# A change to a kernel

A Trainium2 kernel in raw Bass. Each change is traced through the code before it is run; then its result is given, and at the end why.

## The inputs

From the reference program:

~~~python
D_MODEL = 1024
BATCH = 1
SEQ = 256
DEPTH = 1
GRID_W = 64
CTX_LEN = 256
HEAD_DIM = 64
A_HEADS = 4
A_KV_HEADS = 2
A_WIDTH = A_HEADS * HEAD_DIM
A_KV_WIDTH = A_KV_HEADS * HEAD_DIM
HY_WIDTH = 256
HY_ORDER = 2
HY_IN = (HY_ORDER + 1) * HY_WIDTH
HY_BANDS = 16
HY_EMB_DIM = 1 + 2 * HY_BANDS
HY_HIDDEN = 64
HY_FILTER_CH = 2 * HY_ORDER * HY_WIDTH
HY_FAST_DECAY = 0.3
HY_SLOW_DECAY = 1.5
HY_TARGET = 1e-2
D_HEADS = 4
D_VALUE_DIM = 2 * HEAD_DIM
D_WIDTH = D_HEADS * D_VALUE_DIM
D_QK_WIDTH = D_HEADS * 2 * HEAD_DIM
MIX_WIDTH = A_WIDTH + HY_WIDTH + D_WIDTH
IN_SPLITS = (A_WIDTH, A_WIDTH + A_KV_WIDTH, A_WIDTH + 2 * A_KV_WIDTH, A_WIDTH + 2 * A_KV_WIDTH + HY_IN, A_WIDTH + 2 * A_KV_WIDTH + HY_IN + D_QK_WIDTH, A_WIDTH + 2 * A_KV_WIDTH + HY_IN + 2 * D_QK_WIDTH)
IN_WIDTH = A_WIDTH + 2 * A_KV_WIDTH + HY_IN + 2 * D_QK_WIDTH + D_WIDTH
D_FF = 2816
ROPE_THETA = 10000.0
Q_BLOCK = 128
EPS = 1e-6
DEPTH_2 = 2
HEAD_DIM_2 = D_MODEL // 16
SB_HEADS = 6
def setup_inputs(seed=0):
    out = dict(first_inputs(seed))
    for name, value in second_inputs(seed + 1).items():
        if name != "x":
            out[name + "_2"] = value
    return out
def setup_inputs(seed=0):
    import zlib
    import numpy as np
    out = dict(_drawn_inputs(seed))
    spreads = {}
    factors = {'norm1_g': 7.772,
     'norm2_g': 6.061,
     'qn_a': 8.0,
     'kn_a': 8.0,
     'qn_d': 8.0,
     'kn_d': 8.0,
     'lam_q1': 7.451,
     'lam_k1': 8.0,
     'lam_q2': 7.361,
     'lam_k2': 8.0,
     'hy_conv_b': 4.648,
     'hy_fb3': 5.408,
     'hy_freq': 8.0,
     'g_out': 6.52,
     'ffn_conv_b': 8.0,
     'sb_qn_g_2': 8.0,
     'sb_kn_g_2': 8.0,
     'ml_conv_b_2': 4.542,
     'ml_i_b_2': 64.0,
     'sg_vn_g_2': 64.0,
     'sg_b_2': 64.0,
     'out_g_2': 14.049,
     'norm2_g_2': 28.017}
    for name, (base, spread) in spreads.items():
        noise = np.random.default_rng([zlib.crc32(name.encode()), seed]).standard_normal(out[name].shape)
        drawn = base * np.exp(spread * noise) if base else spread * noise
        out[name] = jnp.asarray(drawn.astype(out[name].dtype))
    for name, factor in factors.items():
        out[name] = (out[name] * factor).astype(out[name].dtype)
    return out
~~~

## The kernel

This version passes the check below. Parts that the changes do not touch are left out, as marked.

~~~python
import math
from contextlib import ExitStack
import numpy as np
import concourse.bass as bass
from concourse import mybir
ALU = mybir.AluOpType
ACT = mybir.ActivationFunctionType
F32 = mybir.dt.float32
U32 = mybir.dt.uint32
AX = mybir.AxisListType
P = 128
D = 1024
KC = D // P
T = 256
# ... lines 15 to 24 left out
HY = 256
# ... lines 26 to 29 left out
LAYERS = 2
# ... lines 31 to 36 left out
PH = 8
NK = 128
TOPK = 16
EXPERTS = NK * NK
NSEL = PH * TOPK
WSLOTS = 3
WSIZE = 4096
ROW_TOKENS = 96
TD = T - ROW_TOKENS
GTOK = P // PH
RGROUPS = ROW_TOKENS // GTOK
ROWS = RGROUPS * TOPK
RING = 8
VALUE_LEAD = 8
XTILES = EXPERTS // P
XQ = XTILES // 4
# ... lines 53 to 59 stand in the diff
POOL_ROWS, SUM_LAG = 12, 9
DOTS_BEFORE, DOTS_NUM = 18, 4
EXP_AFTER, SELECT_AFTER = 20, 22
LOWER, UPPER = (0, 1, 2, 3), (4, 5, 6, 7)
# ... lines 64 to 68 left out
COUNTS = dict.fromkeys((
    "gate_in", "y2_done", "sbk_squared", "sbk_mean", "sbk_rooted", "sbk_ready",
    "ml_conv", "ml_exp", "gate_ln", "gate_lf", "gate_a", "m_ready", "ml_d", "ml_w", "ml_v", "expm", "sg_squared",
    "sg_v", "o_exp", "ws_masked", "best_sub", "best_exp", "gate_ready", "w_first"), 1)
COUNTS.update(dict.fromkeys(("sb_wexp", "sb_spm", "sb_w", "ml_d0", "ml_p"), 6))
# ... lines 74 to 80 stand in the diff
_at = 0
for _name, _n in [("bmod", 48), ("n1g", 8), ("n2g", 8), ("hcw", 18), ("hcb", 6), ("gout", 8),
                  ("fcw", 66), ("fcb", 22), ("fb1", 1), ("fb2", 1), ("freq", 1)]:
    C1[_name] = _at
# ... lines 85 to 95 left out
        self.full, self.free = full, free
# ... lines 97 to 104 left out
    def wait_full(self, eng, name):
        bank, n = self.where[name]
        eng.wait_ge(self.full[bank], n + 1)
    def wait_read(self, eng, name):
        bank, n = self.where[name]
        eng.wait_ge(self.free[bank], n + 1)
# ... lines 111 to 121 left out
def build(nc, ins, out):
    ctx = ExitStack()
    with ctx:
# ... lines 125 to 131 left out
        jobs = Jobs(psum_full, psum_free)
        XT = sb("XT", [P, KC, T])
        HT = sb("HT", [P, KC, T])
        arena = sb("arena", [P, ARENA])
        WR = arena[:, 0:WSLOTS * WSIZE].rearrange("p (n c) -> p n c", n=WSLOTS)
        SQF = arena[:, WSLOTS * WSIZE:MAIN]
# ... lines 138 to 140 left out
        def const(n):
            c_at[0] += n
            return KON[:, c_at[0] - n:c_at[0]]
        IDENT, ONES, NONES, LE, LT, NGE = (const(P) for _ in range(6))
        EROW = const(MLH * P)
        COS = const(TB * 32).rearrange("p (b d) -> p b d", b=TB)
        SIN = const(TB * 32).rearrange("p (b d) -> p b d", b=TB)
# ... lines 148 to 153 stand in the diff
        base = sb("base", [P, 1])
        a_at = [MAIN]
        def take(*shape):
            n = int(np.prod(shape))
            v = arena[:, a_at[0]:a_at[0] + n]
            a_at[0] += n
            assert a_at[0] <= ARENA, a_at[0]
            if len(shape) == 2:
                v = v.rearrange("p (a b) -> p a b", a=shape[0])
            if len(shape) == 3:
                v = v.rearrange("p (a b c) -> p a b c", a=shape[0], b=shape[1])
            return v
# ... lines 166 to 199 left out
        Y = view(cc_at, TB, D)
        QT = view(cc_at + 2048, 6, T)
        GAIN = view(kt_at, A_COLS)
        FW3 = view(pr_at, D)
        DECAY = view(pr_at + D, TB, HY)
        ABSH = view(kf_at, TB, 2, 512)
        UT = view(FH_at, 6, T)
        U = view(FH_at + 2048, TB, 768)
        AC = view(cc_at + 4096, 2, 512)
# ... lines 209 to 221 left out
        Y2 = take(TB, D)
# ... lines 223 to 225 left out
        WA = view(wa_at, XTILES, TD)
        QP = view(wa_at, 16, T)
        XG = view(wa_at + 16 * T, KC, T)
        a_at[0] = wa_at + 48 * TD
        SC = take(TB, 16 * NK)
        CAND = take(4, 256)
        SV = take(TB, 256)
        SI = take(TB, 256)
        SIF = take(TB, 256)
# ... lines 235 to 241 stand in the diff
        XNG = take(2, D)
        oh_at = a_at[0]
        OH = take(4, BATCH, P)
        SELT = take(3, T)
        YP = [view(oh_at, D), view(oh_at + D, D), XNG[:, 0, :], XNG[:, 1, :]]
        RC = small[:, 80:82]
        EG, GG, ACTV = (small[:, n * ROWS:(n + 1) * ROWS] for n in range(3))
# ... lines 249 to 254 left out
            "heads_rooted", "heads_ready", "score_max", "probs_mixed", "yf_ready", "y_squared", "y_mean",
            "y_rooted", "y_ready", "conv_a", "gelu_a", "gated")}
        LAYER_NAMES = (
            "columns_in", "layer_params_in", "keys_in", "gate_in", "sb_wexp", "y2_done", "l_squared", "l_added", "l_rooted",
# ... lines 259 to 265 stand in the diff
        now = [0]
        gathered = [sem(f"gathered{j}") for j in range(RING)]
        tick, out_written = sem("tick"), sem("out_written")
        def s(name):
            return S1[name] if name in S1 else S2[name]
        def since(name):
            return now[0] * COUNTS.get(name, 0)
# ... lines 273 to 278 left out
        ctx.enter_context(nc.allow_non_contiguous_dma("layouts"))
        block = ctx.enter_context(nc.Block())
        loads, first_tile = [], []
        ITEMS = [("A", b, h) for b in range(TB) for h in range(4)] + \
# ... lines 283 to 290 stand in the diff
            return SQF[:, 3072 + (t % 2) * 512:3584 + (t % 2) * 512] if t >= MODS_BEFORE_ATTENTION else \
                view(kt_at + A_COLS, 1024)[:, (t % 2) * 512:(t % 2 + 1) * 512]
        def item_parts(i):
            kind, b, h = ITEMS[i]
# ... lines 295 to 297 left out
        def mixes_before(i):
            return sum(ITEMS[n][0] == "D" for n in range(i))
        def bc(ap, *shape):
            return ap.broadcast_to(list(shape))
# ... lines 302 to 304 left out
        PAIRS = TB * PH
        @block.tensor
        def _(pe):
# ... lines 308 to 310 left out
            def begin(name, banks=range(8)):
                bank = banks[turn.get(tuple(banks), 0) % len(banks)]
                turn[tuple(banks)] = turn.get(tuple(banks), 0) + 1
                jobs.place(name, bank)
                n = jobs.where[name][1]
                if n:
                    pe.wait_ge(psum_free[bank], n)
                return psum[bank]
            def end(mm, name):
                mm.then_inc(psum_full[jobs.where[name][0]], 1)
                while used_up:
                    used_up.pop()["last"] = (psum_full[jobs.where[name][0]], jobs.where[name][1] + 1)
            def weights(src, width):
                n = len(loads)
                if callable(src):
                    src = src(now[0])
                tile = {"src": src, "width": width, "n": n, "last": None}
# ... lines 328 to 332 left out
            def mm(o, a, b, start, stop):
                return pe.matmul(o, a, b, start=start, stop=stop, skip_group_check=True)
# ... lines 335 to 375 left out
            def transposes(name, parts, rows=P, banks=range(8)):
                ps = begin(name, banks)
                for j, part in enumerate(parts):
                    last = pe.transpose(ps[0:rows, j * P:(j + 1) * P], part, IDENT)
                end(last, name)
# ... lines 381 to 617 left out
            for layer in range(LAYERS):
# ... lines 619 to 737 left out
                pe.wait_ge(s("y2_ready"), since("y2_ready") + 1)
# ... lines 739 to 746 left out
                for g in range(4):
                    if g == 2:
                        pe.wait_ge(s("y2_ready"), since("y2_ready") + 2)
# ... lines 750 to 754 left out
                for g in range(4):
                    if g % 2 == 1:
                        used_up.append(out_tiles[g // 2][0])
                    close_job(f"lo{g}", out_tiles[g // 2][1], HT, [g % 2 * 256, g % 2 * 256 + P], range(4))
                pe.wait_ge(s("keys_in"), since("keys_in") + 16)
                def sub_scores(t, b):
                    jobs.wait_read(pe, f"pq{2 * t + 1}")
                    name = f"sc{b}{t}"
                    ps = begin(name)
# ... lines 764 to 766 left out
                    end(last, name)
# ... lines 768 to 783 left out
                pe.wait_ge(s("l_normed"), since("l_normed") + 4)
                def expert_scores(q):
                    tile, w = weights(lambda layer: ins["peer_ut_2"][bass.ds(layer * (XQ * P) + q * P, P), :], WSIZE)
                    w = w.rearrange("p (k n) -> p k n", k=KC)
                    for a in range(2):
                        if a == 1:
                            used_up.append(tile)
                        ps = begin(f"u{2 * q + a}", LOWER)
                        for x in range(2):
                            c = (2 * a + x) * P
                            for k in range(KC):
# ... lines 795 to 804 stand in the diff
                        own = slice(b * NSEL, (b + 1) * NSEL)
                        transposes(f"sel{b}", [x[:, own] for x in (BI, BJ, GATE)], banks=UPPER)
                def gate_tiles(n):
                    pe.wait_ge(s("onehot"), since("onehot") + n + 1)
                    if n >= len(UPPER):
                        pe.wait_ge(s("g_stored"), since("g_stored") + n - len(UPPER) + 1)
                    ps = begin(f"g{n}", UPPER)
                    for x in range(BATCH):
                        last = mm(ps[:, x * P:(x + 1) * P], OH[:, 2 * (n % 2) + 1, x, :], OH[:, 2 * (n % 2), x, :], True, True)
                    end(last, f"g{n}")
                def expert_values(q):
# ... lines 816 to 818 left out
                    for a in range(4):
# ... lines 820 to 822 left out
                        for m in range(KC):
                            last = mm(psum[4 + m // 2][:, (m % 2) * T:(m % 2) * T + TD], w[:, a, m * P:(m + 1) * P],
                                      WA[:, i, :], i == 0 and m % 2 == 0, False)
                    last.then_inc(s("v_used"), 1)
                    tile["last"] = (s("v_used"), since("v_used") + q + 1)
                def row_values(g):
                    pe.wait_ge(s("yp_ready"), since("yp_ready") + g + 1)
                    for m in range(KC):
                        c = (m % 2) * T + TD + g * GTOK
                        last = mm(psum[4 + m // 2][:, c:c + GTOK], YP[g % 4][:, m * P:(m + 1) * P], SELG,
                                  False, g == RGROUPS - 1)
                        if g == RGROUPS - 1 and m % 2 == 1:
# ... lines 835 to 843 stand in the diff
                for n, bank in enumerate(UPPER):
                    jobs.place(f"y{n}", bank)
                    pe.wait_ge(psum_free[bank], jobs.where[f"y{n}"][1])
                due = [(g + 1) * XQ // RGROUPS + 2 for g in range(RGROUPS - 1)]
                for q in range(XQ):
                    expert_values(q)
                    if q in due:
                        row_values(due.index(q))
                row_values(RGROUPS - 1)
# ... lines 853 to 857 left out
        def _(act):
# ... lines 859 to 864 left out
            def copy_out(name, dst, src):
                jobs.wait_full(act, name)
                act.activation(dst, src, ACT.Copy).then_inc(psum_free[jobs.where[name][0]], 1)
            def bank(name):
                return psum[jobs.where[name][0]]
            def free(name):
                return psum_free[jobs.where[name][0]]
            act.wait_ge(s("params_in"), 32)
            act.activation(CE[:, :, :], CS[:, :, :], ACT.Exp, scale=-1.0).then_inc(s("silu_exp"), 1)
            def modulation_row(t):
# ... lines 875 to 877 left out
                act.activation(mod_rows(t), bank(f"modr{t}")[:, :], ACT.Copy).then_inc(free(f"modr{t}"), 1)
# ... lines 879 to 940 left out
            for g in range(3):
                jobs.wait_full(act, f"ut{g}")
                act.activation(U[:, :, g * 256:(g + 1) * 256],
                               bank(f"ut{g}")[:, :].rearrange("p (b c) -> p b c", b=TB),
                               ACT.Copy).then_inc(free(f"ut{g}"), 1)
# ... lines 946 to 984 left out
            act.activation(y_squares[:, :, 512:D], Y[:, :, 512:D], ACT.Square).then_inc(s("y_squared"), 1)
# ... lines 986 to 1000 left out
            for layer in range(LAYERS):
# ... lines 1002 to 1079 left out
                root("y2_rooted", y2_stats[:, :, SBH:16], lambda: act.wait_ge(s("y2_mean"), since("y2_mean") + 1))
# ... lines 1081 to 1089 left out
                act.activation(y2_stats[:, :, 0:SBH], y2_stats[:, :, 0:SBH], ACT.Sqrt).then_inc(s("y2_rooted"), 1)
# ... lines 1091 to 1102 left out
                for t in range(4):
                    for j in range(2):
                        m = 2 * t + j
                        copy_out(f"pq{m}", QP[:, 2 * m:2 * m + 2, :],
# ... lines 1107 to 1113 left out
                def row_activations(g):
                    act.wait_ge(s("row_summed"), since("row_summed") + POOL_ROWS)
                    act.wait_ge(s("rows_used"), since("rows_used") + (g + 1) * TOPK - POOL_ROWS)
                    own = ACTV[:, g * TOPK:(g + 1) * TOPK]
                    act.activation(own, own, ACT.Gelu_apprx_tanh).then_inc(s("row_acts"), 1)
                def expert_activations(m):
                    ps = bank(f"u{m}")[:, 0:2 * TD].rearrange("p (i t) -> p i t", i=2)
# ... lines 1121 to 1124 left out
                    if done < TD:
                        last = act.activation(WA[:, 2 * m:2 * m + 2, done:TD], ps[:, :, done:TD],
                                              ACT.Gelu_apprx_tanh)
                    last.then_inc(s("acts_in") if done else free(f"u{m}"), 1)
                def gate_onehots(n):
                    act.wait_ge(s("onehot_raw"), since("onehot_raw") + n + 1)
                    for x in range(BATCH):
                        at = n * BATCH + x
                        rows = OH[:, 2 * (n % 2), x, :]
                        last = act.activation(rows, rows, ACT.Copy, scale=SELT[:, 2, at:at + 1])
                    last.then_inc(s("onehot"), 1)
                def gates_out(n):
                    jobs.wait_full(act, f"g{n}")
                    i = 2 * pairs_before(n)
                    act.activation(
# ... lines 1140 to 1154 stand in the diff
                        act.wait_ge(s("best_sub"), since("best_sub") + 1)
                        act.activation(GATE, GATE, ACT.Exp).then_inc(s("best_exp"), 1)
                    if m == SELECT_AFTER + 1:
                        for b in range(TB):
                            copy_out(f"sel{b}", SELT[:, :, b * P:(b + 1) * P],
# ... lines 1160 to 1162 left out
                        act.wait_ge(s("gate_moved"), layer * 32 + 16)
# ... lines 1164 to 1167 left out
                for g in range(RGROUPS):
                    row_activations(g)
                act.wait_ge(s("row_acts"), since("row_acts") + RGROUPS)
            for g in range(4):
                copy_out(f"xo{g}", Y2[:, :, g * 256:(g + 1) * 256],
                         bank(f"xo{g}")[:, :].rearrange("p (b c) -> p b c", b=TB))
        @block.vector
        def _(dve):
            begin_block()
            steps = Steps(dve, steps_dve)
            def bank(name):
                return psum[jobs.where[name][0]]
            def free(name):
                return psum_free[jobs.where[name][0]]
            def reading(name):
                jobs.wait_full(dve, name)
                return bank(name)
# ... lines 1185 to 1188 left out
            def mean_square(name, slot):
                ps = reading(name)
                dve.tensor_scalar(rstd[:, slot, :], ps[:, 0:T], 1.0 / D, EPS, ALU.mult, ALU.add
# ... lines 1192 to 1199 left out
            def lambda_dots():
# ... lines 1201 to 1203 left out
                dve.tensor_reduce(lam[:, 0:2], HTMP[:, 0:2, 0:HD], AX.X, ALU.add).then_inc(s("lam_dots"), 1)
# ... lines 1205 to 1390 left out
            def gate_tokens(order):
                for b in range(TB):
                    name = f"yi{order}{b}"
                    ps = reading(name)
                    dst = U[:, b, 0:HY] if order == 0 else Y[:, b, 256:512]
# ... lines 1396 to 1402 left out
            for i in range(len(ITEMS) + 1):
# ... lines 1404 to 1418 left out
                if i == 10:
# ... lines 1420 to 1423 left out
                    dve.sem_inc(s("y_done"), 1)
# ... lines 1425 to 1435 left out
            dve.sem_inc(s("y_done"), 1)
# ... lines 1437 to 1458 left out
            def conv_gate(f):
# ... lines 1460 to 1462 left out
                for j in range(2):
                    c = 2 * f + j
                    a, src = AC[:, f % 2, j * T:(j + 1) * T], ps[:, j * T:(j + 1) * T]
# ... lines 1466 to 1474 left out
                dve.sem_inc(s("conv_a"), 1)
            def gate(f):
# ... lines 1477 to 1481 left out
                dve.sem_inc(free(f"fv{f}"), 1)
# ... lines 1483 to 1501 left out
            for layer in range(LAYERS):
# ... lines 1503 to 1510 left out
                def inverse_columns(n):
# ... lines 1512 to 1515 left out
                    dve.sem_inc(s("column_ready"), 1)
# ... lines 1517 to 1526 left out
                for c in range(6):
                    name = f"mq{c}"
                    src = SQF[:, 2048 + c % 2 * T:2048 + (c % 2 + 1) * T]
                    dve.tensor_tensor(src, reading(name)[:, 0:T], rstd[:, 0, :], ALU.mult).then_inc(free(name), 1)
# ... lines 1531 to 1541 left out
                dve.sem_inc(s("ml_conv"), 1)
# ... lines 1543 to 1559 left out
                dve.tensor_copy(BC, ps[:, 0:12].rearrange("p (b h) -> p b h", b=TB)).then_inc(free("bc"), 1)
                jobs.wait_read(dve, "bc")
# ... lines 1562 to 1586 left out
                dve.sem_inc(s("ml_d"), 1)
# ... lines 1588 to 1647 left out
                dve.sem_inc(s("y2_done"), 1)
# ... lines 1649 to 1670 left out
                def normalise(part):
                    steps(dve.reciprocal(st[:, :, part], st[:, :, part]))
                    dve.tensor_tensor(y[:, :, part, :], y[:, :, part, :],
                                      bc(st[:, :, part].unsqueeze(3), P, TB, part.stop - part.start, HD),
                                      ALU.mult).then_inc(s("y2_ready"), 1)
                dve.wait_ge(s("y2_rooted"), since("y2_rooted") + 1)
# ... lines 1677 to 1681 left out
                dve.wait_ge(s("y2_rooted"), since("y2_rooted") + 2)
# ... lines 1683 to 1694 left out
                for g in range(4):
                    dve.tensor_tensor(HT[:, 2 * g:2 * g + 2, :], XG[:, 2 * g:2 * g + 2, :],
                                      bc(rstd[:, 0, :].unsqueeze(1), P, 2, T), ALU.mult
                                      ).then_inc(s("l_normed"), 1)
# ... lines 1699 to 1717 left out
                def choose(b, t):
                    jobs.wait_read(dve, f"sc{b}{t}")
                    top16([(SC[:, b, n * NK:(n + 1) * NK], SV[:, b, n * TOPK:(n + 1) * TOPK],
                            SI[:, b, n * TOPK:(n + 1) * TOPK]) for n in range(4 * t, 4 * t + 4)])
                    wide = (P, 2, TOPK, TOPK)
                    at = b * NSEL + t * 2 * TOPK
                    own, subs = slice(at, at + 2 * TOPK), slice(t * 4 * TOPK, (t + 1) * 4 * TOPK)
                    h0 = 2 * (t % 2)
                    sv, sif = (x[:, b, subs].rearrange("p (h c k) -> p h c k", c=2, k=TOPK) for x in (SV, SIF))
                    steps.later(dve.tensor_copy(SIF[:, b, subs], SI[:, b, subs].bitcast(U32)))
                    steps(dve.tensor_tensor(
                        CAND[:, h0:h0 + 2, :].rearrange("p h (a b) -> p h a b", a=TOPK),
                        bc(sv[:, :, 0, :].unsqueeze(3), *wide), bc(sv[:, :, 1, :].unsqueeze(2), *wide), ALU.add))
                    top16([(CAND[:, h0 + h, :], BV[:, at + h * TOPK:at + (h + 1) * TOPK],
                            BP[:, at + h * TOPK:at + (h + 1) * TOPK]) for h in range(2)])
                    ranks, numbers = (BA[:, own], BB[:, own]), (BI[:, own], BJ[:, own])
                    steps.later(dve.tensor_scalar(ranks[0].bitcast(U32), BP[:, own].bitcast(U32), 4, None,
                                                  ALU.logical_shift_right))
                    steps(dve.tensor_scalar(ranks[1].bitcast(U32), BP[:, own].bitcast(U32), 15, None,
                                            ALU.bitwise_and))
                    steps.later(dve.tensor_copy(ranks[0], ranks[0].bitcast(U32)))
                    steps(dve.tensor_copy(ranks[1], ranks[1].bitcast(U32)))
                    eqs, prods = ([x[:, 2 * n:2 * n + 2, :].rearrange("p h (k a) -> p h k a", k=TOPK)
                                   for n in range(2)] for x in (EQ, PROD))
                    found = [steps.later(dve.tensor_tensor(
                        eq, bc(rank.rearrange("p (h k) -> p h k", k=TOPK).unsqueeze(3), *wide),
                        bc(IOTA[:, 0:TOPK].unsqueeze(1).unsqueeze(1), *wide), ALU.is_equal)) for eq, rank in zip(eqs, ranks)]
                    picked = []
                    for half in range(2):
                        steps.wait(found[half])
                        picked.append(steps.later(dve.tensor_tensor(
                            prods[half], eqs[half], bc(sif[:, :, half, :].unsqueeze(2), *wide), ALU.mult)))
                    for half in range(2):
                        steps.wait(picked[half])
                        done = steps.later(dve.tensor_reduce(
                            numbers[half].rearrange("p (h k) -> p h k", k=TOPK), prods[half], AX.X, ALU.add))
                    steps.wait(done)
# ... lines 1755 to 1767 stand in the diff
                                                 accum_out=ACTV[:, n:n + 1]).then_inc(s("rows_used"), 1)
                def onehots(n):
                    if n >= 2:
                        jobs.wait_full(dve, f"g{n - 2}")
                    at = n * BATCH
                    dve.tensor_tensor(OH[:, 2 * (n % 2):2 * (n % 2) + 2, :, :],
                                      bc(SELT[:, 0:2, at:at + BATCH].unsqueeze(3), P, 2, BATCH, P),
                                      bc(IOTA.unsqueeze(1).unsqueeze(1), P, 2, BATCH, P), ALU.is_equal
                                      ).then_inc(s("onehot_raw"), 1)
                def gate_first(n):
# ... lines 1778 to 1783 left out
                    ps = reading(f"g{n}")
# ... lines 1785 to 1788 left out
                def gate_second(m):
# ... lines 1790 to 1792 left out
                    ps = reading(f"u{m}")[:, 0:2 * TD].rearrange("p (i t) -> p i t", i=2)
                    w = WA[:, 2 * m:2 * m + 2, 0:done]
                    dve.tensor_tensor(w, ps[:, :, 0:done], w, ALU.mult).then_inc(free(f"u{m}"), 1)
                def row_sums(first, count):
                    for n in range(first, first + count):
                        g, m = n // TOPK, ROWS + n
                        j = m % RING
                        y, w = YP[g % 4], ACTV[:, n:n + 1]
                        if n % TOPK == 0 and g >= 4:
                            dve.wait_ge(s("yp_used"), since("yp_used") + g - 3)
                        dve.wait_ge(gathered[j], layer * slot_uses(j) + (m // RING + 1) * 16)
                        if n % TOPK == 0:
                            dve.tensor_scalar(y, GR[j], w, None, ALU.mult).then_inc(s("rows_used"), 1)
                        else:
                            dve.scalar_tensor_tensor(y, GR[j], w, y, ALU.mult, ALU.add).then_inc(s("rows_used"), 1)
# ... lines 1808 to 1816 stand in the diff
                dve.tensor_tensor(gt, bv, bc(bv[:, :, 0:1], P, PAIRS, TOPK), ALU.subtract
                                  ).then_inc(s("best_sub"), 1)
                steps(dve.tensor_scalar(base[:, :], base[:, :], float(EXPERTS), None, ALU.add))
                row_dots(POOL_ROWS, 2)
                dve.wait_ge(s("best_exp"), since("best_exp") + 1)
                steps(dve.tensor_reduce(BP[:, 0:PAIRS], gt, AX.X, ALU.add))
                steps(dve.reciprocal(BP[:, 0:PAIRS], BP[:, 0:PAIRS]))
                dve.tensor_tensor(gt, gt, bc(BP[:, 0:PAIRS].unsqueeze(2), P, PAIRS, TOPK), ALU.mult
                                  ).then_inc(s("gate_ready"), 1)
                row_dots(POOL_ROWS + 2, DOTS_BEFORE - POOL_ROWS - 2)
# ... lines 1827 to 1831 left out
                for m in range(FIRST_GATED, PAIRS_U):
                    if gated_before(m):
                        gate_second(m)
                    for n in range(gated_before(m), gated_before(m + 1)):
# ... lines 1836 to 1838 left out
                        if n == GBATCHES - 1:
                            for last in range(GBATCHES - 4, GBATCHES):
                                jobs.wait_read(dve, f"g{last}")
                            dve.sem_inc(s("w_first"), 1)
                    upto = min(ROWS, DOTS_BEFORE + (m + 1 - FIRST_GATED) * DOTS_NUM // 2)
                    row_dots(dots, upto - dots)
                    dots = upto
                row_dots(dots, ROWS - dots)
                dve.wait_ge(s("gate_moved"), layer * 32 + 32)
                for g in range(RGROUPS):
                    own = slice(g * TOPK, (g + 1) * TOPK)
                    dve.wait_ge(s("row_acts"), since("row_acts") + g + 1)
                    steps(dve.tensor_tensor(ACTV[:, own], ACTV[:, own], GG[:, own], ALU.mult))
                    row_sums(g * TOPK, TOPK)
                for g in range(4):
                    ps = reading(f"y{g}")
# ... lines 1855 to 1860 left out
        @block.gpsimd
        def _(pool):
            begin_block()
            def slot_uses(j):
# ... lines 1865 to 1881 stand in the diff
                        n = m % ROWS
                        j = m % RING
                        if RING <= m < RING + POOL_ROWS:
                            pool.wait_ge(s("row_summed"), since("row_summed") + m - RING + 1)
                        elif m >= RING:
# ... lines 1887 to 1894 stand in the diff
                def add_squares(n):
                    two = SQ[:, 0, 0:2, :]
                    for g in (1, 2, 3):
                        pool.wait_ge(s("l_squared"), since("l_squared") + 4 * n + g + 1)
                        if g > 1:
                            pool.wait_ge(s("l_added"), since("l_added") + 3 * n + g - 1)
                        pool.tensor_tensor(two, two, SQ[:, 0, 2 * g:2 * g + 2, :], ALU.add
# ... lines 1902 to 1919 stand in the diff
                    pool.wait_ge(gathered[j], layer * slot_uses(j) + (n // RING + 1) * 16)
# ... lines 1921 to 1927 stand in the diff
                    if n >= 2:
                        gathers("peer_u_2", RING + n - 2, 1)
# ... lines 1930 to 1938 stand in the diff
        def _(sp):
            begin_block()
            def load(dst, src, name):
                sp.dma_start(dst, src).then_inc(s(name), 16)
            def stream(tile, before, src):
# ... lines 1944 to 1946 left out
                dst = WR[:, n % WSLOTS, 0:tile["width"]]
                if len(src.shape) == 3:
                    dst = dst.rearrange("p (a d) -> p a d", a=src.shape[1])
                sp.dma_start(dst, src).then_inc(weights_in[n % WSLOTS], 16)
            load(CS[:, :, :], ins["c"], "params_in")
            load(CP[:, :], ins["cols_1"], "params_in")
            for n, tile in enumerate(loads):
                stream(tile, loads[n - WSLOTS], tile["src"])
# ... lines 1955 to 1985 left out
            rows = out.rearrange("a (b p) d -> p (a b) d", p=P)
            for g in range(4):
                jobs.wait_read(sp, f"xo{g}")
                sp.dma_start(rows[:, :, g * 256:(g + 1) * 256], Y2[:, :, g * 256:(g + 1) * 256]
                             ).then_inc(out_written, 16)
            sp.wait_ge(out_written, 64)
def _tiles(w, width):
    k, n = w.shape
    return np.ascontiguousarray(w.reshape(k // P, P, n // width, width).transpose(2, 1, 0, 3)).reshape(
        n // width, P, (k // P) * width)
def _strip(w, cuts):
    return np.concatenate([_tiles(w[:, a:a + n], n)[0] for a, n in cuts], axis=1)
def _columns(v):
    v = np.asarray(v)
    return np.ascontiguousarray(v.reshape(-1, P).T)
def _pad(v):
    return np.concatenate([v.reshape(-1, 1), np.zeros((P - v.size, 1), v.dtype)])
def _constants():
    f = np.float32
    i = np.arange(P)
    le = (i[:, None] <= i[None, :]).astype(f)
    lt = (i[:, None] < i[None, :]).astype(f)
    nge = -(i[:, None] >= i[None, :]).astype(f)
    erow = np.zeros((P, MLH, P), f)
    for h in range(MLH):
        erow[h, h] = 1.0
    n_freq = HD // 4
    inv = (10000.0 ** (-np.arange(n_freq, dtype=f) / f(n_freq))).astype(f)
# ... lines 2014 to 2019 stand in the diff
    pos = t.astype(np.float64)
    tt = (pos / (T - 1))[:, None]
    w = 2.0 * math.pi * pos[:, None] / T
    bands = np.linspace(1e-4, 15, 16)
# ... lines 2024 to 2030 stand in the diff
    split = lambda m: m.reshape(TB, P, T).transpose(1, 0, 2)
    dft = np.stack([split(np.cos(th)), split(np.sin(th)), split(np.cos(th).T / T), split(np.sin(th).T / T)],
                   axis=1).astype(f)
    return consts, np.ascontiguousarray(decay), np.ascontiguousarray(dft)
def kernel(**inputs):
    import concourse.bacc as bacc
    from concourse.bass_utils import run_bass_kernel_spmd
    a = {k: np.asarray(v) for k, v in inputs.items()}
    cat = np.concatenate
    consts, decay, dft = _constants()
    channel = lambda x: np.ascontiguousarray(x[0].T.reshape(KC, P, T).transpose(1, 0, 2))
    w_in = a["w_in"][0]
    w_in = cat([w_in[:, 0:256], w_in[:, 1280:1792], w_in[:, 256:384], w_in[:, 1792:2304], w_in[:, 384:512],
                w_in[:, 2304:2816], w_in[:, 512:1280]], axis=1)
    w_up = a["w_up"][0]
    w_up = cat([w_up[:, 0:FF].reshape(D, FC // 2, 256), w_up[:, FF:].reshape(D, FC // 2, 256)], axis=2)
    w_down = a["w_down"][0].reshape(FC // 2, 2, P, D).transpose(0, 2, 1, 3).reshape(FC // 2, P, 2 * D)
    rep = lambda v, n: np.tile(v[0], n)
    gains = cat([rep(a["qn_a"], 4), rep(a["qn_d"], 8), rep(a["kn_a"], 2), rep(a["kn_d"], 8)])
    rows = cat([a["lam_q1"][0], a["lam_k1"][0], a["lam_q2"][0], a["lam_k2"][0], a["hy_bias"][0].reshape(-1)])
    every = lambda v: np.ascontiguousarray(np.broadcast_to(v, (P, v.shape[-1])))
    cols_1 = cat([_columns(a["b_mod"][0]), _columns(a["norm1_g"][0]), _columns(a["norm2_g"][0]),
                  _columns(a["hy_conv_w"][0]), _columns(a["hy_conv_b"][0]), _columns(a["g_out"][0]),
                  _columns(a["ffn_conv_w"][0]), _columns(a["ffn_conv_b"][0]),
                  _pad(a["hy_fb1"][0]), _pad(a["hy_fb2"][0]), _pad(a["hy_freq"][0])], axis=1)
    w2 = a["w_in_2"]
    w2 = cat([w2[:, :, 0:1152], w2[:, :, 1920:3212], w2[:, :, 1152:1920]], axis=2)
    cuts = Z_TILES + [(Z_COLS, 384), (Z_COLS + 384, 384)]
    cols_2 = [cat([_columns(a["norm1_g_2"][l]), _columns(a["norm2_g_2"][l]), _columns(a["ml_conv_w_2"][l]),
# ... lines 2060 to 2062 left out
                  axis=1) for l in range(LAYERS)]
    both = lambda f: np.ascontiguousarray(cat([f(l) for l in range(LAYERS)], axis=0))
    wide = lambda w: _strip(w, [(c, 512) for c in range(0, w.shape[1], 512)])
    arrays = {
        "x": channel(a["x"]), "ctx": channel(a["ctx"]),
        "c": np.ascontiguousarray(np.stack([a["c"][0], a["c_ctx"]]).reshape(2, KC, P).transpose(2, 1, 0)),
# ... lines 2069 to 2093 left out
~~~

## The check

Each version is built for the chip and then run in the instruction-level simulator with its race detector on. The run must end, and the outputs must be finite and agree with the reference within bounds. A version can fail by a data race, a semaphore race, a deadlock, NaN or inf, wrong values, a read of memory that it has not written, or a refusal by the build. The simulator fills memory that was never written with NaN and refuses most reads of bytes that still belong to an earlier tile.

## Change 1, to the kernel above

~~~diff
--- before.py
+++ after.py
@@ -53,7 +53,7 @@
 HALF = XTILES // 2
 BATCH = 4
 GBATCHES = TD // BATCH
-ARENA = 46204
+ARENA = 46196
 MAIN = WSLOTS * WSIZE + 4096
 PAIRS_U = XTILES // 2
 FIRST_GATED = 24
@@ -74,7 +74,7 @@
 COUNTS.update(dict.fromkeys(("l_rooted", "ml_ready", "y2_squared", "y2_mean", "y2_rooted", "y2_ready"), 2))
 COUNTS.update(dict.fromkeys(("onehot_raw", "onehot", "g_stored"), GBATCHES))
 COUNTS.update(columns_in=16, layer_params_in=16, keys_in=16, l_squared=8, l_added=6, l_normed=4, x_weighted=KC, z_weighted=KC, mq_scaled=6, column_ready=2, l_inverse=2, sb_exp=3,
-              idx_ready=4, row_product=POOL_ROWS, row_summed=POOL_ROWS, v_used=XQ, row_acts=RGROUPS,
+              idx_ready=4, idx_picked=1, chooser=1, replicated=RGROUPS, row_product=POOL_ROWS, row_summed=POOL_ROWS, v_used=XQ, row_acts=RGROUPS,
               acts_in=sum(gated_before(m) > 0 for m in range(PAIRS_U)), yp_ready=RGROUPS, yp_used=RGROUPS - 1,
               rows_used=2 * ROWS - POOL_ROWS)
 C1 = {}
@@ -148,6 +148,7 @@
         IOTA = const(P)
         SELG = const(GTOK)
         PAIR = const(2)
+        OWN = const(PH)
         ZT = const(T)
         rstd = sb("rstd", [P, 2, T])
         small = sb("small", [P, 3 * ROWS])
@@ -235,7 +236,9 @@
         EQ = take(4, 256)
         PROD = take(4, 256)
         BA, BB, BP, BV, BI, BJ, GATE, EIDX = (take(TB * NSEL) for _ in range(8))
-        XNS = take(D)
+        XR = take(KC, P)
+        PICK = PROD.rearrange('p a b -> p (a b)')[:, 0:RGROUPS * NSEL]
+        CHOOSE = take(RGROUPS, P)
         assert a_at[0] <= wa_at + XTILES * TD
         a_at[0] = wa_at + XTILES * TD
         GR = [SQF[:, n * D:(n + 1) * D] for n in range(4)] + [take(D) for _ in range(RING - 4)]
@@ -259,7 +262,7 @@
             "l_normed", "x_weighted", "l_inverse", "column_ready", "z_weighted", "mq_scaled", "sbk_squared", "sbk_mean", "sbk_rooted", "sbk_ready", "sb_exp", "sb_spm", "sb_w",
             "ml_conv", "ml_exp", "ml_ready", "gate_ln", "gate_lf", "gate_a", "m_ready", "ml_d0", "ml_d",
             "ml_w", "ml_p", "ml_v", "expm", "sg_squared", "sg_v", "o_exp", "ws_masked", "y2_squared", "y2_mean",
-            "y2_rooted", "y2_ready", "best_sub", "best_exp", "idx_ready", "row_product", "row_summed", "rows_moved", "onehot_raw", "idx_moved", "gate_ready", "gate_moved",
+            "y2_rooted", "y2_ready", "best_sub", "best_exp", "idx_ready", "row_product", "row_summed", "onehot_raw", "idx_picked", "chooser", "replicated", "gate_ready", "gate_moved",
             "onehot", "g_stored", "w_first", "acts_in", "v_used", "row_acts", "yp_ready",
             "yp_used", "rows_used")
         S2 = {n: sem(n) for n in LAYER_NAMES}
@@ -283,8 +286,9 @@
                 [("D", b, h) for b in range(TB) for h in range(4)]
         LF = GA[:, 0:2, 0:MLH]
         GATE_A = GA[:, 2:4, 0:MLH]
-        bounce = nc.dram_tensor("bounce", (2, ROW_TOKENS, NSEL), F32).ap()
-        row_tokens = nc.dram_tensor("row_tokens", (ROW_TOKENS, D), F32).ap()
+        bounce = nc.dram_tensor("bounce", (ROW_TOKENS, NSEL), F32).ap()
+        IDX_AFTER = 5
+        SPREAD_AFTER = [0, 1, 27, 34, 42, 50]
         QA = view(one_end, TB * 2, 2 * HD)
         STAT = view(one_end + 512, 4, 24)
         def mod_rows(t):
@@ -795,10 +799,27 @@
                                 last = mm(ps[:, x * TD:(x + 1) * TD], w[:, k, c:c + P], HT[:, k, 0:TD],
                                           k == 0, k == KC - 1)
                         end(last, f"u{2 * q + a}")
+                        if 2 * q + a in SPREAD_AFTER:
+                            spread_rows(SPREAD_AFTER.index(2 * q + a))
+                        if 2 * q + a == IDX_AFTER:
+                            row_indices()
                         if 2 * q + a == SELECT_AFTER:
                             selections()
                         for n in range(gated_before(2 * q + a), gated_before(2 * q + a + 1)):
                             gate_tiles(n)
+                def spread_rows(g):
+                    pe.wait_ge(s("replicated"), since("replicated") + g + 1)
+                    for half in range(2):
+                        transposes(f"xn{g}{half}", [XR[:, 4 * half + j, :] for j in range(4)], banks=UPPER)
+                def row_indices():
+                    pe.wait_ge(s("idx_ready"), since("idx_ready") + 4)
+                    pe.wait_ge(s("chooser"), since("chooser") + 1)
+                    for half in range(2):
+                        ps = begin(f"ix{half}", UPPER)
+                        for j in range(RGROUPS // 2):
+                            last = mm(ps[:, j * NSEL:(j + 1) * NSEL],
+                                      CHOOSE[:, half * RGROUPS // 2 + j, :], EIDX[:, NSEL:2 * NSEL], True, True)
+                        end(last, f"ix{half}")
                 def selections():
                     pe.wait_ge(s("gate_ready"), since("gate_ready") + 1)
                     for b in range(TB):
@@ -835,9 +856,6 @@
                             end(last, f"y{m // 2}")
                     if g < RGROUPS - 1:
                         last.then_inc(s("yp_used"), 1)
-                for half in range(2):
-                    transposes(f"xn{half}", [HT[:, 4 * half + j, TD:T] for j in range(4)], rows=ROW_TOKENS,
-                               banks=UPPER)
                 for q in range(XQ):
                     expert_scores(q)
                 pe.wait_ge(s("w_first"), since("w_first") + 1)
@@ -1140,15 +1158,28 @@
                         WA[:, i:XTILES, n * BATCH:(n + 1) * BATCH].rearrange("p i t -> p t i"),
                         bank(f"g{n}")[:, :].rearrange("p (x i) -> p x i", x=BATCH)[:, :, i:XTILES], ACT.Copy
                         ).then_inc(s("g_stored"), 1)
-                for half in range(2):
-                    copy_out(f"xn{half}", XNS[0:ROW_TOKENS, half * 512:(half + 1) * 512],
-                             bank(f"xn{half}")[0:ROW_TOKENS, :])
+                def replicate(g):
+                    own = HT[:, :, TD + g * GTOK:TD + (g + 1) * GTOK]
+                    act.activation(XR.rearrange("p c (t h) -> p c t h", h=PH), bc(own.unsqueeze(3), P, KC, GTOK, PH),
+                                   ACT.Copy).then_inc(s("replicated"), 1)
+                act.wait_ge(s("l_normed"), since("l_normed") + 4)
+                replicate(0)
+                def rows_spread(g):
+                    if g >= 2:
+                        act.wait_ge(s("rows_used"), since("rows_used") + (g - 1) * TOPK - POOL_ROWS)
+                    for half in range(2):
+                        copy_out(f"xn{g}{half}", XNG[:, g % 2, half * 512:(half + 1) * 512],
+                                 bank(f"xn{g}{half}")[:, :])
                 def row_sum(n):
                     act.wait_ge(s("row_product"), since("row_product") + n + 1)
                     act.activation(GR[n % RING], GR[n % RING], ACT.Copy, accum_out=ACTV[:, n:n + 1]
                                    ).then_inc(s("row_summed"), 1)
                 for m in range(PAIRS_U):
                     expert_activations(m)
+                    if m in SPREAD_AFTER:
+                        rows_spread(SPREAD_AFTER.index(m))
+                    if m + 1 in SPREAD_AFTER:
+                        replicate(SPREAD_AFTER.index(m + 1))
                     if 0 <= m - SUM_LAG < POOL_ROWS:
                         row_sum(m - SUM_LAG)
                     if m == EXP_AFTER:
@@ -1755,13 +1786,14 @@
                     if b == 1:
                         steps(dve.scalar_tensor_tensor(BA[:, own], BI[:, own], float(NK), BJ[:, own],
                                                        ALU.mult, ALU.add))
-                        steps(dve.tensor_scalar(BA[:, own], BA[:, own], base[:, 0:1], None, ALU.add))
-                        dve.tensor_copy(EIDX[:, own].bitcast(U32), BA[:, own]).then_inc(s("idx_ready"), 1)
+                        dve.tensor_scalar(EIDX[:, own], BA[:, own], base[:, 0:1], None, ALU.add
+                                          ).then_inc(s("idx_ready"), 1)
                 def row_dots(first, count):
                     for n in range(first, first + count):
                         g, j = n // TOPK, n % RING
                         if n % TOPK == 0 or n == POOL_ROWS:
-                            dve.wait_ge(s("rows_moved"), layer * (16 + RGROUPS * 16) + 16 + max(g + 1, 2) * 16)
+                            for half in range(2):
+                                jobs.wait_read(dve, f"xn{g}{half}")
                         dve.wait_ge(gathered[j], layer * slot_uses(j) + (n // RING + 1) * 16)
                         dve.tensor_tensor_reduce(out=GR[j], in0=GR[j], in1=XNG[:, g % 2, :], scale=1.0,
                                                  scalar=0.0, op0=ALU.mult, op1=ALU.add,
@@ -1808,9 +1840,25 @@
                         dve.wait_ge(s("rows_used"), since("rows_used") + m + 1 - POOL_ROWS)
                         if n % TOPK == TOPK - 1:
                             dve.sem_inc(s("yp_ready"), 1)
+                def pick_indices():
+                    for half in range(2):
+                        ps = reading(f"ix{half}")
+                        n = RGROUPS // 2 * NSEL
+                        dve.tensor_tensor(
+                            PICK[:, half * n:(half + 1) * n].rearrange("p (g h k) -> p g h k", h=PH, k=TOPK),
+                            ps[:, 0:n].rearrange("p (g h k) -> p g h k", h=PH, k=TOPK),
+                            bc(OWN.unsqueeze(1).unsqueeze(3), P, RGROUPS // 2, PH, TOPK), ALU.mult
+                            ).then_inc(free(f"ix{half}"), 1)
+                    for half in range(2):
+                        jobs.wait_read(dve, f"ix{half}")
+                    steps(dve.tensor_reduce(ACTV.rearrange("p (g k) -> p g k", k=TOPK),
+                                            PICK.rearrange("p (g h k) -> p g k h", h=PH, k=TOPK), AX.X, ALU.add))
+                    dve.tensor_copy(EG.bitcast(U32), ACTV).then_inc(s("idx_picked"), 1)
                 for t in range(4):
                     choose(1, t)
-                for t in range(4):
+                choose(0, 0)
+                pick_indices()
+                for t in range(1, 4):
                     choose(0, t)
                 bv = BV.rearrange("p (h k) -> p h k", k=TOPK)
                 gt = GATE.rearrange("p (h k) -> p h k", k=TOPK)
@@ -1865,17 +1913,14 @@
                 return len(range(j, 2 * ROWS, RING)) * 16
             for layer in range(LAYERS):
                 begin_layer(layer)
-                def move_out(n, src, name):
-                    pool.dma_start(bounce[n], src[P - ROW_TOKENS:P, NSEL:2 * NSEL]).then_inc(s(name), 16)
-                def move_in(n, dst, name):
+                def move_out(src, name):
+                    pool.dma_start(bounce, src[P - ROW_TOKENS:P, NSEL:2 * NSEL]).then_inc(s(name), 16)
+                def move_in(dst, name):
                     pool.wait_ge(s(name), layer * 32 + 16)
                     pool.sem_inc(tick, 1)
                     pool.dma_start(dst.rearrange("p (g k) -> p g k", k=TOPK),
-                                   bounce[n].rearrange("(g t) (h k) -> (t h) g k", t=GTOK, k=TOPK)
+                                   bounce.rearrange("(g t) (h k) -> (t h) g k", t=GTOK, k=TOPK)
                                    ).then_inc(s(name), 16)
-                def spread_rows(g):
-                    pool.dma_start(XNG[:, g % 2, :], bc(row_tokens[g * GTOK:(g + 1) * GTOK, :].unsqueeze(1),
-                                                        GTOK, PH, D)).then_inc(s("rows_moved"), 16)
                 def gathers(table, first, count):
                     rows = ins[table].rearrange("l e d -> (l e) d")
                     for m in range(first, first + count):
@@ -1887,8 +1932,6 @@
                             pool.wait_ge(s("rows_used"), since("rows_used") + m - RING - POOL_ROWS + 1)
                         if m >= ROWS + VALUE_LEAD:
                             pool.wait_ge(s("v_used"), since("v_used") + (m - ROWS - VALUE_LEAD) // (ROWS // XQ) + 1)
-                        if m < ROWS and m % TOPK == RING - 1 and TOPK < m < (RGROUPS - 1) * TOPK:
-                            spread_rows(m // TOPK + 1)
                         pool.indirect_dma_start(
                             out=GR[j], out_offset=None, in_=rows, in_offset=bass.IndirectOffsetOnAxis(
                                 ap=EG[:, n:n + 1].bitcast(U32), axis=0)).then_inc(gathered[j], 16)
@@ -1902,18 +1945,11 @@
                                            ).then_inc(s("l_added"), 1)
                 add_squares(0)
                 add_squares(1)
-                for half in range(2):
-                    jobs.wait_read(pool, f"xn{half}")
-                pool.dma_start(row_tokens, XNS[0:ROW_TOKENS, :]).then_inc(s("rows_moved"), 16)
-                pool.wait_ge(s("rows_moved"), layer * (16 + RGROUPS * 16) + 16)
-                pool.sem_inc(tick, 1)
-                spread_rows(0)
-                spread_rows(1)
                 jobs.wait_read(pool, "sc03")
-                pool.wait_ge(s("idx_ready"), since("idx_ready") + 4)
-                move_out(0, EIDX, "idx_moved")
-                move_in(0, EG, "idx_moved")
-                pool.wait_ge(s("idx_moved"), layer * 32 + 32)
+                pool.tensor_copy(CHOOSE.rearrange("p g (t h) -> p (g t) h", h=PH),
+                                 bc(IDENT[:, P - ROW_TOKENS:P].unsqueeze(2), P, ROW_TOKENS, PH)
+                                 ).then_inc(s("chooser"), 1)
+                pool.wait_ge(s("idx_picked"), since("idx_picked") + 1)
                 pool.sem_inc(tick, 1)
                 def row_product(n):
                     j = n % RING
@@ -1921,7 +1957,8 @@
                     pool.sem_inc(tick, 1)
                     pool.tensor_tensor(GR[j], GR[j], XNG[:, 0, :], ALU.mult).then_inc(s("row_product"), 1)
                 gathers("peer_u_2", 0, RING)
-                pool.wait_ge(s("rows_moved"), layer * (16 + RGROUPS * 16) + 48)
+                for half in range(2):
+                    jobs.wait_read(pool, f"xn0{half}")
                 pool.sem_inc(tick, 1)
                 for n in range(POOL_ROWS):
                     row_product(n)
@@ -1930,9 +1967,9 @@
                 at = RING + POOL_ROWS
                 gathers("peer_u_2", at - 2, 2)
                 pool.wait_ge(s("gate_ready"), since("gate_ready") + 1)
-                move_out(1, GATE, "gate_moved")
+                move_out(GATE, "gate_moved")
                 gathers("peer_u_2", at, 6)
-                move_in(1, GG, "gate_moved")
+                move_in(GG, "gate_moved")
                 gathers("peer_u_2", at + 6, ROWS - at - 6)
                 gathers("peer_v_2", ROWS, ROWS)
         @block.sync
@@ -2014,6 +2051,7 @@
     t = np.arange(T)
     ang = np.concatenate([(t // 64).astype(f)[:, None] * inv, (t % 64).astype(f)[:, None] * inv], axis=1)
     rope = [x.reshape(TB, P, 32).transpose(1, 0, 2).reshape(P, TB * 32) for x in (np.cos(ang), np.sin(ang))]
+    own = (i[:, None] % PH == np.arange(PH)[None, :]).astype(f)
     pair = (i[:, None] % 32 == np.arange(2)[None, :]).astype(f)
     iota = np.broadcast_to(np.arange(P, dtype=f), (P, P))
     selg = (i[:, None] // PH == np.arange(GTOK)[None, :]).astype(f)
@@ -2024,7 +2062,7 @@
     z = np.concatenate([tt, np.cos(bands * w), -np.sin(bands * w)], axis=1).T
     zt = np.concatenate([z, np.zeros((P - z.shape[0], T))])
     consts = np.concatenate([np.eye(P), np.ones((P, P)), -np.ones((P, P)), le, lt, nge, erow.reshape(P, -1),
-                             *rope, iota, selg, pair, zt], axis=1).astype(f)
+                             *rope, iota, selg, pair, own, zt], axis=1).astype(f)
     deltas = np.linspace(math.log(1e-2) / 1.5, math.log(1e-2) / 0.3, HY)
     decay = np.exp(-tt * np.abs(deltas)).astype(f).reshape(TB, P, HY).transpose(1, 0, 2)
     th = math.pi * (2 * t[None, :] + 1) * t[:, None] / (2 * T)
~~~

### Trace

1. Hunks in diff order.
   - `ARENA` falls by 8 floats.
   - `COUNTS` gains `idx_picked`, `chooser` and `replicated`; `rows_moved` and `idx_moved` leave the layer names.
   - `OWN` (8 columns) joins the constants.
   - `XNS` becomes `XR` (8x128); `PICK` is laid over `PROD`; `CHOOSE` (6x128) is new.
   - `bounce` shrinks and `row_tokens` goes; `IDX_AFTER` and `SPREAD_AFTER` appear.
   - PE: `spread_rows` and `row_indices` run inside `expert_scores`, in banks 4 to 7; the early `xn` transposes go.
   - ACT: `replicate` and `rows_spread` run inside the pair loop.
   - DVE: `EIDX` becomes float, `row_dots` waits on `xn` jobs, and `pick_indices` runs after `choose(0, 0)`.
   - Pool: the index bounce and row spreads go, and `CHOOSE` is built.
   - Host: `own` is added.

2. Constants. Device order is IOTA, SELG, PAIR, OWN, ZT and host order is `iota, selg, pair, own, zt`, so they agree. The arena's end depends on the hidden `wa_at`, so whether 46196 suffices cannot be summed. The reset `a_at[0] = wa_at + XTILES * TD` shows that `XR` and `CHOOSE` do not move the end.

3. Index path. `CHOOSE[:, g, t*8+h]` is column 32+16g+t of the identity, so the matmul places EIDX of token partition 32+16g+t on output row t*8+h. `OWN` keeps column group h = p % 8, and the reduction over h leaves 16 numbers per group: 6x16 = 96 = `ROWS`. Each half holds 3x128 = 384 floats, under the 512 of a bank. The product has one PSUM input and one SBUF input, which is legal. EIDX is finite on all 128 rows because all four `choose(1, t)` write it, so zero products stay zero.

4. `PICK` over `PROD`: could `choose(0, 0)` still be reading PROD? Its `steps.wait(done)` follows the reduction. PICK needs 768 of 1024 floats, and the `jobs.wait_read` lines precede its own reduction, which goes through `steps(...)` before `choose(0, 1)` writes PROD. `ACTV` feeds the copy to EG. Gathers, and hence later ACTV writers, start only after `idx_picked`. This use is sound.

5. XNG reuse. `rows_spread(2)` waits for `rows_used` at 1*16-12 = 4, meaning rows 12 to 15. Rows 0 to 11 are covered because ACT ran `row_sum` for all twelve by m = 20. `rows_spread(3)` waits for 20, or row 31, which DVE reaches at m = 30 (18+14 = 32) ahead of ACT's m = 34. Groups 4 and 5 need rows 47 and 63, reached at m = 38 and 46, before 42 and 50. Row 32 is wanted at DVE m = 31, after the spread at 27. No cycle shows here.

6. XR between groups. `replicate(1)` at m = 0 follows `rows_spread(0)`, whose `copy_out` waits for the transposes. The same holds for later groups, so replicate against replicate is ordered. That leaves other users of the same bytes.

7. Where is XR? `a_at[0] = wa_at + 48 * TD` starts at offset 7680 inside `WA = view(wa_at, XTILES, TD)`, which is 128x160 = 20480 floats.
   - SC 4096 reaches 11776, CAND 1024 reaches 12800, and SV, SI, SIF reach 14336.
   - EQ and PROD reach 16384, and eight of 256 reach 18432.
   - XR therefore holds 18432 to 19455 and CHOOSE ends at 20223, which passes the assert.
   - 18432 = 115*160+32 and 19456 = 121*160+96, so XR is WA tiles 115 (column 32 on) to 121 (up to column 95).

8. Who writes those tiles during the loop? `gates_out(n)` stores `WA[:, i:XTILES, n * BATCH:(n + 1) * BATCH]` with `i = 2 * pairs_before(n)`. The store runs to tile 127, so while i is at most 115 each gate batch writes four columns in every tile of XR's range. The old XNS was finished through `row_tokens` early, before the gates; the removed `jobs.wait_read(pool, f"xn{half}")` and transfer belonged to that early use. Now `SPREAD_AFTER` ends 27, 34, 42, 50, and gating starts at `FIRST_GATED = 24`.

9. Does something order the gate stores with XR's readers? Around pair 34, ACT at m = 33 runs `replicate(3)` and then continues into the gate work of that trip. PE, after u34, waits `replicated` at since+4 and transposes XR. A gate store in ACT's m = 33 tail writes, for example, tile 116 column 4n, an XR byte. Its `wait_full` for `g{n}` names a tile PE issued before these transposes, so nothing holds the store until the transposes have read. ACT waits for `xn3*` only in `rows_spread(3)` at m = 34, after that store. The trip in which `gates_out` is called is among the omitted lines; 40 batches over pairs 24 to 63 make gate work during these trips hard to avoid.

10. Were a schedule to avoid that overlap, the values would still break. `replicate(2)` at m = 26, and surely `replicate(5)` at m = 49, overwrite gates already stored for the early token batches in tiles 116 to 120. `gate_second(m)` at m = 58 to 60 multiplies `WA[:, 2 * m:2 * m + 2, 0:done]` by the activations, so normalised activations stand in for softmax gates over hundreds of experts. FIFO order on ACT does not help, since the later write is the wrong one.

11. Bank rotation. Banks go xn0* 4,5; xn1* 6,7; ix 4,5; sel 6,7. With one gate tile per pair, g0 to g2 take 4,5,6, xn2* takes 7,4 and g3 takes 5, which held g1. `gate_tiles(3)` has no `g_stored` wait because n < 4; its `onehot` wait and `begin`'s free wait stand. Whether they cover ACT's read of g1 depends on the omitted lines of `gate_first` and the ACT loop, so this remains a second possible race.

12. Weighing. The index path, XNG and PICK hold. XR shares live bytes with WA while gates are being stored: PE reads them under `replicated` while ACT may store gates there, and the gates themselves are overwritten. The unordered access is met in the loop before any output can be compared, so a data race is the forecast, with wrong values as the runner-up.

Verdict before the run: it fails with a data race (chance of passing: 5 in 100).

### Result

The version failed with a data race.

~~~text
RaceCondition: Single-core race (core 0)
WRITE(arena) without proper synchronization with prior op WRITE(arena) which is Activation instruction #318, but this WRITE is only synchronized with Activation instructions through #311.
Prior Instruction I-8873 : ACT Activation out=[dt.float32@arena_set+35144:[[46196, 128], [1, 1024]]] in=[dt.float32@HT_set+192:[[2048, 128], [256, 8], [1, 16], [0, 8]], 0, 1, 0] func=ActivationFunctionType.Copy  update:S[replicated]++1
Current Instruction I-8875 : ACT Activation wait:S[psum_full5]>=33 out=[dt.float32@arena_set+25364:[[46196, 128], [1, 4], [160, 74]]] in=[dt.float32@psum5_set+54:[[512, 128], [128, 4], [1, 74]], 0, 1, 0] func=ActivationFunctionType.Copy  update:S[g_stored]++1
~~~

## Trying a fix

Steps 7, 8 and 10 found the shared bytes. `arena_set+35144` is XR written by `replicate(2)` (HT offset 192 = 160+2*16). The refused write, 25364 with rows 160 apart, is `gates_out(3)` from tile 54. Step 9's bank readers come later. XR needs storage outside WA.

~~~diff
--- before.py
+++ after.py
@@ -75,5 +75,5 @@
 COUNTS.update(dict.fromkeys(("onehot_raw", "onehot", "g_stored"), GBATCHES))
 COUNTS.update(columns_in=16, layer_params_in=16, keys_in=16, l_squared=8, l_added=6, l_normed=4, x_weighted=KC, z_weighted=KC, mq_scaled=6, column_ready=2, l_inverse=2, sb_exp=3,
-              idx_ready=4, idx_picked=1, chooser=1, replicated=RGROUPS, row_product=POOL_ROWS, row_summed=POOL_ROWS, v_used=XQ, row_acts=RGROUPS,
+              idx_ready=4, idx_picked=1, chooser=1, replicated=2 * RGROUPS, row_product=POOL_ROWS, row_summed=POOL_ROWS, v_used=XQ, row_acts=RGROUPS,
               acts_in=sum(gated_before(m) > 0 for m in range(PAIRS_U)), yp_ready=RGROUPS, yp_used=RGROUPS - 1,
               rows_used=2 * ROWS - POOL_ROWS)
@@ -237,5 +237,5 @@
         PROD = take(4, 256)
         BA, BB, BP, BV, BI, BJ, GATE, EIDX = (take(TB * NSEL) for _ in range(8))
-        XR = take(KC, P)
+        XR = rstd[:, :, :].rearrange("p s (c q) -> p (s c) q", q=P)
         PICK = PROD.rearrange('p a b -> p (a b)')[:, 0:RGROUPS * NSEL]
         CHOOSE = take(RGROUPS, P)
@@ -809,7 +809,7 @@
                             gate_tiles(n)
                 def spread_rows(g):
-                    pe.wait_ge(s("replicated"), since("replicated") + g + 1)
                     for half in range(2):
-                        transposes(f"xn{g}{half}", [XR[:, 4 * half + j, :] for j in range(4)], banks=UPPER)
+                        pe.wait_ge(s("replicated"), since("replicated") + 2 * g + half + 1)
+                        transposes(f"xn{g}{half}", [XR[:, j, :] for j in range(4)], banks=UPPER)
                 def row_indices():
                     pe.wait_ge(s("idx_ready"), since("idx_ready") + 4)
@@ -828,6 +828,6 @@
                 def gate_tiles(n):
                     pe.wait_ge(s("onehot"), since("onehot") + n + 1)
-                    if n >= len(UPPER):
-                        pe.wait_ge(s("g_stored"), since("g_stored") + n - len(UPPER) + 1)
+                    if n >= 2:
+                        pe.wait_ge(s("g_stored"), since("g_stored") + n - 1)
                     ps = begin(f"g{n}", UPPER)
                     for x in range(BATCH):
@@ -1159,10 +1159,10 @@
                         bank(f"g{n}")[:, :].rearrange("p (x i) -> p x i", x=BATCH)[:, :, i:XTILES], ACT.Copy
                         ).then_inc(s("g_stored"), 1)
-                def replicate(g):
-                    own = HT[:, :, TD + g * GTOK:TD + (g + 1) * GTOK]
-                    act.activation(XR.rearrange("p c (t h) -> p c t h", h=PH), bc(own.unsqueeze(3), P, KC, GTOK, PH),
+                def replicate(g, half):
+                    own = HT[:, 4 * half:4 * half + 4, TD + g * GTOK:TD + (g + 1) * GTOK]
+                    act.activation(XR.rearrange("p c (t h) -> p c t h", h=PH), bc(own.unsqueeze(3), P, 4, GTOK, PH),
                                    ACT.Copy).then_inc(s("replicated"), 1)
                 act.wait_ge(s("l_normed"), since("l_normed") + 4)
-                replicate(0)
+                replicate(0, 0)
                 def rows_spread(g):
                     if g >= 2:
@@ -1171,4 +1171,6 @@
                         copy_out(f"xn{g}{half}", XNG[:, g % 2, half * 512:(half + 1) * 512],
                                  bank(f"xn{g}{half}")[:, :])
+                        if half == 0:
+                            replicate(g, 1)
                 def row_sum(n):
                     act.wait_ge(s("row_product"), since("row_product") + n + 1)
@@ -1180,5 +1182,5 @@
                         rows_spread(SPREAD_AFTER.index(m))
                     if m + 1 in SPREAD_AFTER:
-                        replicate(SPREAD_AFTER.index(m + 1))
+                        replicate(SPREAD_AFTER.index(m + 1), 0)
                     if 0 <= m - SUM_LAG < POOL_ROWS:
                         row_sum(m - SUM_LAG)
~~~

XR now uses the 512 floats of `rstd`, likely idle between the fourth `l_normed` and the next layer, one half at a time. `copy_out` proves PE has read a half before ACT replaces it; `replicated` counts 12. SBUF does not grow. The wait for `g_stored` n-1 covers banks shifted by spreads, step 11's worry. Risks: a hidden `rstd` user, and PE now stalling behind ACT's `rows_used` wait; the needed rows come from earlier pairs, so no cycle is expected. Chance of passing: 77 in 100.

The patched version passed the check.

The run confirms that moving `XR` out of `WA` cures the fault for the check; the patched version was not run on a chip. That `rstd` is idle was a guess at left-out lines. PE now waits for ACT between halves, so that overlap goes. The `g_stored` hunk was not tested alone. "Step 9's bank readers" is wrong: step 9 names PE's transposes reading `XR`.

## Why change 1 failed

Two ACT compute writes to the same bytes need a semaphore path or an explicit drain between them, even on one engine; the message shows it for this pair. PE's wait for `replicated` would have carried that path, but only through `xn2`, and `g3` was issued before it. Before the change, Pool waited for both `xn` copies and moved `XNS` to `row_tokens` before the index transfers, so the tile was dead when gate stores began.

On a chip. This kernel was not run on a chip.

The trace in hindsight. The forecast was right. Steps 7 and 8 decided it: `XR` occupies tiles 115 to 121, and gate stores run through them. Step 9 named a sibling pair, the store against PE's transposes around m = 33; the reported pair is two ACT writes, with the prior one called at m = 26. Step 9's trip for `gates_out` rested on left-out lines.

Step 11 is false in "xn2* takes 7,4 and g3 takes 5, which held g1". Had g3 followed xn2 on PE, its wait would have carried `replicated`, and #318 would have counted as synchronised. So g3 came before xn2. Bank 5 for g3 then puts g0 to g2 in 6, 7 and 4, where step 11 has 4, 5 and 6; omitted code must shift the rotation.

Step 11's second possible race, g3 over g1 in one bank, falls with that rotation. A gate tile issued after a spread can still take the bank of the gate tile two before it, and the patched version waits for that tile's store. Step 10's lost gates were not seen in a run, but the message supports them: it places the store of `g3` soon after `replicate(2)`, and `replicate(5)` at m = 49 writes tiles 116 to 120 again before `gate_second` reads them. The patched version removes them too, since `XR` no longer shares bytes with `WA`.

To carry over, for the check. When a scratch tile laid inside a larger buffer is kept in use later than before, work out its element range and check every strided store into the larger buffer during the new lifetime, including stores by the same engine with no semaphore path between them.
